# A change to a kernel

A Trainium2 kernel in raw Bass. Each change is traced through the code before it is run; then its result is given, and at the end why.

## The inputs

From the reference program:

~~~python
D_MODEL = 1024
BATCH = 1
SEQ = 512
DEPTH = 1
DEC_BATCH = 8
DEC_SEQ = 4
PAST_LEN = 1024
PAGE_SIZE = 128
D_A = D_MODEL // 2
G_A = 4
C_G = D_A // G_A
CHUNK = 128
HEAD_DIM = 64
H_G = 8
GROUPS = ((128, 1), (512, 4), (2048, 16))
N_GROUPS = 3
N_HEADS_B = H_G * N_GROUPS
D_QKV = N_HEADS_B * HEAD_DIM
D_B_OUT = H_G * HEAD_DIM
N_KEYS = 129
SUB_BLOCK = 128
ROT_DIM = HEAD_DIM // 4
ROPE_THETA = 500000.0
D_FF = 4 * D_MODEL
D_PLE = 256
D_IN = 2 * D_A + 3 * D_QKV + 2 * D_MODEL
EPS = 1e-6
NEG = -1e30
kernel_name = "gated_gmlp_dilated_attn_decoder_step"
_drawn_inputs = setup_inputs
def setup_inputs(seed: int = 0) -> dict:
    key = jax.random.key(seed)
    ks = jax.random.split(key, 32)
    f32 = jnp.float32
    def nrm(k, shape, scale=1.0):
        return jax.random.normal(k, shape, f32) * scale
    def gain(k, shape):
        return 1.0 + 0.05 * jax.random.normal(k, shape, f32)
    out = {
        "x_prompt": nrm(ks[0], (BATCH, SEQ, D_MODEL)),
        "x_sample": nrm(ks[1], (DEC_BATCH, DEC_SEQ, D_MODEL)),
        "p_prompt": nrm(ks[2], (DEPTH, BATCH, SEQ, D_PLE)),
        "p_sample": nrm(ks[3], (DEPTH, DEC_BATCH, DEC_SEQ, D_PLE)),
        "cache_kv_w128": nrm(ks[4], (DEPTH, DEC_BATCH, 2, min(GROUPS[0][0], PAST_LEN), H_G, HEAD_DIM)),
        "cache_kv_w512": nrm(ks[5], (DEPTH, DEC_BATCH, 2, min(GROUPS[1][0], PAST_LEN), H_G, HEAD_DIM)),
        "cache_kv_w2048": nrm(ks[6], (DEPTH, DEC_BATCH, 2, min(GROUPS[2][0], PAST_LEN), H_G, HEAD_DIM)),
        "g_mix": gain(ks[7], (DEPTH, D_MODEL)),
        "w_in": nrm(ks[8], (DEPTH, D_MODEL, D_IN), D_MODEL ** -0.5),
        "g_v": gain(ks[9], (DEPTH, D_A)),
        "w_s": nrm(ks[10], (DEPTH, G_A, CHUNK, CHUNK), CHUNK ** -0.5),
        "b_s": 1.0 + 0.1 * nrm(ks[11], (DEPTH, G_A, CHUNK)),
        "g_q": gain(ks[12], (DEPTH, HEAD_DIM)),
        "g_k": gain(ks[13], (DEPTH, HEAD_DIM)),
        "w_oa": nrm(ks[14], (DEPTH, D_A, D_MODEL), D_A ** -0.5),
        "w_ob": nrm(ks[15], (DEPTH, D_B_OUT, D_MODEL), D_B_OUT ** -0.5),
        "w_o": nrm(ks[16], (DEPTH, D_MODEL, D_MODEL), D_MODEL ** -0.5),
        "g_ffn": gain(ks[17], (DEPTH, D_MODEL)),
        "w_ff1": nrm(ks[18], (DEPTH, D_MODEL, D_FF), D_MODEL ** -0.5),
        "w_ff2": nrm(ks[19], (DEPTH, D_FF, D_MODEL), D_FF ** -0.5),
        "g_ple": gain(ks[20], (DEPTH, D_MODEL)),
        "w_ple_gate": nrm(ks[21], (DEPTH, D_MODEL, D_MODEL), D_MODEL ** -0.5),
        "w_ple_proj": nrm(ks[22], (DEPTH, D_PLE, D_MODEL), D_PLE ** -0.5),
    }
    return out
def setup_inputs(seed=0):
    import zlib
    import numpy as np
    out = dict(_drawn_inputs(seed))
    spreads = {}
    factors = {'g_q': 8.0, 'g_ple': 23.658}
    for name, (base, spread) in spreads.items():
        noise = np.random.default_rng([zlib.crc32(name.encode()), seed]).standard_normal(out[name].shape)
        drawn = base * np.exp(spread * noise) if base else spread * noise
        out[name] = __import__('jax').numpy.asarray(drawn.astype(out[name].dtype))
    for name, factor in factors.items():
        out[name] = (out[name] * factor).astype(out[name].dtype)
    return out
~~~

## The kernel

This version passes the check below. Parts that the changes do not touch are left out, as marked.

~~~python
import numpy as np
import concourse.bass as bass
from concourse import mybir
from contextlib import ExitStack
F32, F32R, BF16 = mybir.dt.float32, mybir.dt.float32r, mybir.dt.bfloat16
ALU, ACT, AX = mybir.AluOpType, mybir.ActivationFunctionType, mybir.AxisListType
D, SEQ, NB, T = 1024, 512, 8, 4
NS = NB * T
NT = SEQ + NS
HALF = NT // 2
H, HD, NG = 8, 64, 3
WIN = (128, 512, 1024)
# ... lines 13 to 18 left out
PANELS = []
# ... lines 20 to 26 left out
P_FF = len(PANELS)
# ... lines 28 to 38 left out
UNIT = {}
# ... lines 40 to 53 left out
def zc(u):
    return sum(STAGED[:u + 1]) + max(0, u + 1 - U_FF)
# ... lines 56 to 63 left out
MIXED = [PANELS.index(("wo", 0, i)) for i in (2, 3)]
# ... lines 65 to 68 left out
def first_unit(p):
    return UNIT["wo", 2 * PANELS[p][2]] if p in MIXED else U_FF + 2 * (p - P_FF)
# ... lines 71 to 115 left out
def late_split(s):
    _, kind, _, _, sub = UNITS[s]
    return sub == 0 and (kind in NATURAL or kind == "oa")
def stores_heads(u):
    _, kind, g, _, sub = UNITS[u]
# ... lines 121 to 218 left out
def build(nc, t):
    ctx = ExitStack()
    with ctx:
        base = (nc.sbuf_base + 31) // 32 * 32
        A_H = 0
        A_W = A_H + 2 * KD * NT * 4
# ... lines 225 to 239 left out
        h_hi = sb("h_hi", [128, KD, NT], F32R, A_H)
        h_lo = sb("h_lo", [128, KD, NT], F32R, A_H + KD * NT * 4)
        w_raw = sb("w_raw", [128, 2, 1024], F32, A_W)
        w_hi = sb("w_hi", [128, 2, 2048], F32R, A_W + 8192)
        w_lo = sb("w_lo", [128, 2, 2048], F32R, A_W + 8192 + 16384)
# ... lines 245 to 295 left out
        A_K = at
        identb = sb("identb", [128, 128], BF16, A_K)
        masks = sb("masks", [128, 5, 128], BF16, A_K + 256)
        ident = sb("ident", [128, 128], F32, A_K + 1792)
# ... lines 300 to 337 left out
        psSO = pb("psSO", [128, 2, 512])
        psS, psO = psSO[:, 0], psSO[:, 1]
        def sem(name):
# ... lines 341 to 346 stand in the diff
        sq_ready, ssq_ready, rstd_ready = sem("sq_ready"), sem("ssq_ready"), sem("rstd_ready")
        lo_rows = sem("lo_rows")
        fin_ready = sem("fin_ready")
        fin_stored = [sem("fin_stored0"), sem("fin_stored1"), sem("heads_stored")]
        gelu_arg, gelu_tanh = sem("gelu_arg"), sem("gelu_tanh")
        v_stored = [[sem(f"v_stored{g}_{i}") for i in range(2)] for g in range(NG)]
        vn_stored, v_residues = [sem(f"vn_stored{g}") for g in range(NG)], [sem(f"v_residues{i}") for i in range(2)]
        t_ready, t_out, s_ready, max_ready = sem("t_ready"), sem("t_out"), sem("s_ready"), sem("max_ready")
        mask_written = sem("mask_written")
        exp_done, pv_ready, o_out = sem("exp_done"), sem("pv_ready"), sem("o_out")
        o_moved = sem("o_moved")
        chunk_landed = [sem(f"chunk_landed{r}") for r in range(RING)]
        late_landed = [sem(f"late_landed{r}") for r in range(RING)]
        q_landed, keys_used, values_used = sem("q_landed"), sem("keys_used"), sem("values_used")
        cache_copied = sem("cache_copied")
        MERGED = {UNIT["ob", m]: m for m in range(KD)}
        smp_masked, smp_exp, smp_den = sem("smp_masked"), sem("smp_exp"), sem("smp_den")
        top_row, top_all, top_exp, den_all, acc_ready = sem("top_row"), sem("top_all"), sem("top_exp"), sem("den_all"), sem("acc_ready")
        va_sq, va_rstd, va_done, va_stored = sem("va_sq"), sem("va_rstd"), sem("va_done"), sem("va_stored")
        mix_done, ab_hi, ab_lo = sem("mix_done"), sem("ab_hi"), sem("ab_lo")
        al_arg, al_exp, b_ready = sem("al_arg"), sem("al_exp"), sem("b_ready")
        ws_in, ws_done, ws_rows = sem("ws_in"), sem("ws_done"), sem("ws_rows")
        ident_in, g_row_in, g_spread, x_tile_in = sem("ident_in"), sem("g_row_in"), sem("g_spread"), [sem(f"x_tile_in{a}") for a in range(5)]
        const_in, const2_in, x_sq, x_rstd, x_scaled = sem("const_in"), sem("const2_in"), sem("x_sq"), sem("x_rstd"), sem("x_scaled")
        xt_ready = sem("xt_ready")
        h_hi_done, h_lo_done = sem("h_hi_done"), sem("h_lo_done")
        x2_in, p_in = sem("x2_in"), sem("p_in")
        x_gained, xc_summed, xc_hi_done, xc_lo_done = sem("x_gained"), sem("xc_summed"), sem("xc_hi_done"), sem("xc_lo_done")
        w_summed, part_out = sem("w_summed"), sem("part_out")
        half_ready, half_z, half_x = sem("half_ready"), sem("half_z"), sem("half_x")
        xsq, ss_done, hid_hi, hid_lo = sem("xsq"), sem("ss_done"), sem("hid_hi"), sem("hid_lo")
        n_sum, n_ms, n_pow, n_diag, gate_tanh = (sem("n_sum"), sem("n_ms"), sem("n_pow"), sem("n_diag"), sem("gate_tanh"))
        zeroed, y_nat, y_stored = sem("zeroed"), sem("y_nat"), sem("y_stored")
        dve_step, pool_step, act_step = sem("dve_step"), sem("pool_step"), sem("act_step")
        def wview(p, hh, j=None):
# ... lines 382 to 449 left out
        def x_bank(a, half):
            return psT[:, half] if a in (0, 3) else (psS, psO)[half][:]
# ... lines 452 to 466 left out
        def _(sp):
            def load_panel(p):
                q = raw_before(p)
                j = (p - P_FF) // FF_PANELS if P_FF <= p < P_PG else None
                for hh in range(2):
                    if q is not None:
                        sp.wait_ge(w_lo_done, SPLITS[q] + (4 - hh if seven(q) else hh + 1))
# ... lines 474 to 479 left out
                    nk = 1024 // (256 if p >= P_FF else COLS.get(PANELS[p][0], 256))
                    dst = raw(p, hh) if p >= P_FF or p in MIXED else w_raw[:, hh].rearrange("p (k n) -> p k n", k=nk)
                    sp.dma_start(dst, wview((p - P_FF) % FF_PANELS if j is not None else p, hh, j)).then_inc(w_landed[raw_set(p)][hh], 16)
# ... lines 483 to 492 left out
            def load_queries(g):
# ... lines 494 to 496 left out
                src = q_rows[g].rearrange("(b t) f -> b t f", t=T)
                for tt in range(T):
# ... lines 499 to 504 stand in the diff
            sp.dma_start(xs[:], t["x_sample"]).then_inc(x_tile_in[4], 16)
            for dst, name in ((identb, "c_identb"), (cs, "c_rot"), (masks, "c_masks"), (tril, "c_tril"), (kmask, "c_kmask")):
# ... lines 507 to 563 left out
            for m0, m1 in ((0, 4), (4, 7), (7, 8)):
                cols = slice(128 * m0, 128 * m1)
# ... lines 566 to 580 left out
        def _(act):
# ... lines 582 to 586 left out
            def split_hi(pp, r, free):
                for hh in range(2):
                    act.wait_ge(w_landed[0][hh], (pp + 1) * 16)
                    if hh == 0 and free is not None:
                        act.wait_ge(unit_ready, free)
                    nc.scalar.copy(w_hi[:, r, hh * 1024:(hh + 1) * 1024], w_raw[:, hh]).then_inc(w_hi_done, 1)
# ... lines 593 to 595 left out
            def raw_hi(p, hh):
                act.wait_ge(w_landed[raw_set(p)][hh], raw_loads(p) * 16)
                pair_hi(p, hh, 0 if seven(p) else hh)
            def one_hi(p):
                n = SEVENS.index(p)
                act.wait_ge(w_landed[raw_set(p)][0], raw_loads(p) * 16)
                if p in MIXED:
                    act.wait_ge(t_ready, TINDEX[("xs",)] + 1)
                if n >= 2:
                    act.wait_ge(unit_ready, READY[SEVENS[n - 2], "p1"])
                nc.scalar.copy(one_place(p)[0], raw(p, 0)[:, :, 0:128]).then_inc(w_hi_done, 1)
            def sums_hi(p, hh, n):
                act.wait_ge(w_summed, 4 * SEVENS.index(p) + 4)
                pair_hi(p, hh, n)
# ... lines 610 to 641 left out
            def evacuate(u):
# ... lines 643 to 652 left out
                if kind in ("k", "q", "va"):
                    r = stage_slot(u)
                    if sub == 2:
                        nc.scalar.copy(sq[0:NS, r, 256:512], gm[NS:2 * NS, u % 3, 0:256]).then_inc(lo_rows, 1)
                    else:
                        if kind == "va":
                            nc.scalar.activation(sq[:, r, 0:n], src, ACT.Square, scale=GELU_A ** 0.5).then_inc(sq_ready, 1)
                        nc.scalar.copy(z[:, r, 0:n], src).then_inc(unit_out, 1)
# ... lines 661 to 663 left out
                elif kind == "u":
                    r = stage_slot(u)
                    nc.scalar.activation(two(sq[:, r]), src, ACT.Square, scale=GELU_A ** 0.5).then_inc(sq_ready, 1)
                    nc.scalar.copy(two(z[:, r]), src).then_inc(unit_out, 1)
                elif kind == "v":
# ... lines 669 to 674 left out
                    else:
                        nc.scalar.copy(Sn[0:NS], gm[NS:2 * NS, u % 3, 0:256]).then_inc(lo_rows, 1)
                    if sub < 2:
                        act.wait_ge(unit_out, u + 1)
                    cols = slice(256 * i, 256 * i + 256)
                    if sub < 2 and g > 0:
                        for x in range(2 * sub, 2 * sub + 2):
                            dst = t[f"kvp{g}"][1, 128 * x:128 * x + 128, cols].rearrange("p (h d) -> p h d", h=4)
                            act.dma_start(dst, V[g % 2][:, x, 4 * i:4 * i + 4, 0:HD]).then_inc(v_stored[g][i], 16)
                    elif sub == 1:
                        dst = t["kvp0"][1, :, cols].rearrange("i (h d) -> i h d", h=4)
                        act.dma_start(dst, V[0][:, 3, 4 * i:4 * i + 4, 0:HD]).then_inc(v_stored[g][i], 16)
                elif kind in ("ga", "gb"):
                    if kind == "ga":
# ... lines 689 to 693 left out
                        if m == 4:
                            act.wait_ge(z_used, zc(UNIT["oa", 3]))
# ... lines 696 to 700 left out
                            act.wait_ge(t_ready, TINDEX[("bt", 3)] + 1)
                        out = thb[:, m]
                    nc.scalar.activation(two(out), src, ACT.Tanh, scale=0.5).then_inc(unit_out, 1)
                elif kind == "pj":
                    if sub == 0:
                        act.wait_ge(h_lo_done, HP)
                    nc.scalar.copy(two(proj[:, sub]), src).then_inc(unit_out, 1)
                else:
                    r = stage_slot(u)
                    nc.scalar.copy(two(z[:, r]), src).then_inc(unit_out, 1)
                if kind == "wo":
# ... lines 712 to 717 stand in the diff
                act.wait_ge(gelu_arg, GELU.index(u) + 1)
                r = (zc(u) - 1) % 2
                rows, n = (128, NT) if kind == "u" else (128, 512) if sub < 2 else (NS, 256)
                nc.scalar.activation(sq[0:rows, r, 0:n], sq[0:rows, r, 0:n], ACT.Tanh, scale=GELU_B).then_inc(gelu_tanh, 1)
            def square_samples(u):
                r = (zc(u) - 1) % 2
                act.wait_ge(unit_out, u + 1)
                if summed_by_act(u):
                    square_heads(u, slice(NS, 2 * NS), slice(NS, 2 * NS), z[0:NS, r, 0:256], 4, r)
# ... lines 727 to 729 left out
            def merged_hi(m):
                act.wait_ge(z_used, zc(UNIT["ob", m]))
                nc.scalar.mul(h_hi[:, m], mA[:, m], 0.5).then_inc(h_hi_done, 1)
            def square_x(m, n, zu):
                act.wait_ge(z_used, zu)
                if n >= 2:
                    act.wait_ge(ss_done, n - 1)
                if n == 4:
                    act.wait_ge(h_lo_done, HP + 3)
                nc.scalar.activation((sqf if 4 <= n < KD else sq)[:, m % 2], xT[:, m], ACT.Square).then_inc(xsq, 1)
            def mixed_hi(n):
                x, src, scale = ((2, 0, 0.5), (0, 1, 0.5), (1, 1, -0.5), (3, 1, 0.5))[n]
                act.wait_ge(xc_summed, n + 1)
                nc.scalar.mul(tc_hi[x][:], xc_sum[src][:], scale).then_inc(xc_hi_done, 1)
# ... lines 744 to 750 stand in the diff
                    part(p, 1)
# ... lines 752 to 761 stand in the diff
                    part(p, 1)
                    part(p, 2)
# ... lines 764 to 771 stand in the diff
                    act.wait_ge(w_lo_done, SPLITS[ff_panel(NFF - 1, 5)] + 2)
                nc.scalar.activation(h_hi[:, m], xT[:, m], ACT.Copy, scale=gcol[:, n + 1, m:m + 1]).then_inc(h_hi_done, 1)
            def take_transposes(job):
# ... lines 775 to 778 left out
                if kind == "qk":
# ... lines 780 to 784 left out
                    if g:
                        dst = (qT if qk == "q" else kT)[g % 2][:, 2 * i:2 * i + 2].rearrange("p c (a n) -> p c a n", a=4)
                        nc.scalar.copy(dst[:, :, :, 64 * sub:64 * sub + 64],
                                       src.rearrange("p (c n a) -> p c a n", c=2, a=4)).then_inc(t_out, 1)
                    else:
                        nc.scalar.copy(dst, src.rearrange("p (c n) -> p c n", c=2)).then_inc(t_out, 1)
                    if qk == "k":
                        act.wait_ge(fin_ready, kqn(u) + 1)
                        f = fin[:, sub]
                        cols = slice(256 * i, 256 * i + 256)
                        done = fin_stored[sub]
                        if g == 0:
                            if sub == 1:
                                act.dma_start(t["kvp0"][0, :, cols], f[:, 256:512]).then_inc(done, 16)
# ... lines 799 to 801 left out
                elif kind == "pt":
# ... lines 803 to 806 left out
                    nc.scalar.copy(PT[:, j % 2, c0:512], src[:, c0:512]).then_inc(t_out, 1)
                elif kind == "ws":
                    nc.scalar.copy(wsT[:], src.rearrange("p (g n) -> p g n", g=4)).then_inc(t_out, 1)
                elif kind == "m1":
                    nc.scalar.copy(mt, src[0:H, 0:128]).then_inc(t_out, 1)
                elif kind == "m2":
                    nc.scalar.copy(sm[:, 5], src[:, 0:H]).then_inc(t_out, 1)
                elif kind == "ds":
                    nc.scalar.copy(sm[:, 6], src[:, 0:H]).then_inc(t_out, 1)
                elif kind == "sb":
                    v = src[:, 0:4 * NS].rearrange("p (c n) -> p c n", c=4)
                    nc.scalar.copy(x2_hi[:, 4:8, SEQ:NT], v).then_inc(ab_hi, 1)
                    nc.scalar.copy(sq[:, 0, 0:4 * NS], src[:, 0:4 * NS]).then_inc(t_out, 1)
                elif kind == "mix":
                    g = job[1]
                    act.wait_ge(z_used, zc(UNIT["u", 3]))
                    if g >= 1:
                        act.wait_ge(mix_done, g)
                    nc.scalar.copy(sq[:, (g + 1) % 2, 0:SEQ], src).then_inc(t_out, 1)
                elif kind == "mixs":
                    act.wait_ge(z_used, zc(UNIT["u", 3]))
                    nc.scalar.copy(sq[:, 0, 0:4 * NS], src[:, 0:4 * NS]).then_inc(t_out, 1)
                elif kind == "bt":
# ... lines 830 to 833 left out
                    nc.scalar.copy(sq[:, c % 2, 0:SEQ], src).then_inc(t_out, 1)
                elif kind == "x":
                    k = job[1]
                    nc.scalar.copy(xT[:, k, 0:SEQ], src).then_inc(t_out, 1)
                elif kind == "xs":
                    nc.scalar.copy(xT[:, :, SEQ:NT], src[:, 0:KD * NS].rearrange("p (k n) -> p k n", k=KD)).then_inc(t_out, 1)
                elif kind == "p":
                    k = job[1]
                    act.wait_ge(z_used, zc(UNIT["ob", 7]))
                    nc.scalar.copy(pT_hi[:, k, 0:SEQ], src).then_inc(h_hi_done, 1)
                    nc.scalar.copy(sqf[:, k, 0:SEQ], src).then_inc(t_out, 1)
                elif kind == "ps":
                    act.wait_ge(h_lo_done, HP + 2)
                    v = src[:, 0:2 * NS].rearrange("p (k n) -> p k n", k=2)
                    nc.scalar.copy(pT_hi[:, :, SEQ:NT], v).then_inc(h_hi_done, 1)
                    nc.scalar.copy(sqf[:, 0, 0:2 * NS].rearrange("p (k n) -> p k n", k=2), v).then_inc(t_out, 1)
            def take_output(j):
# ... lines 851 to 861 left out
                nc.scalar.copy(dst, psO[:, 0:W * n].rearrange("p (a d) -> p a d", d=W)).then_inc(o_out, 1)
            def store_sample_heads(u):
# ... lines 864 to 866 left out
                cols = slice(256 * i, 256 * i + 256)
                dst = t[f"kvs{g}"][:, 0, WIN[g] - T:WIN[g], cols] if qk == "k" else q_rows[g, :, cols]
                act.dma_start(dst, fs).then_inc(fin_stored[2], 16)
            def square_tile(a):
                rows = 128 if a < 4 else NS
                act.wait_ge(x_tile_in[a], 16)
# ... lines 873 to 899 stand in the diff
                nc.scalar.copy(hs[x][:, :, 0:NS], v[:, 4 * x:4 * x + 4]).then_inc(h_hi_done, 1)
            nc.scalar.copy(h_hi[:, :, SEQ:NT], v).then_inc(h_hi_done, KD - 2)
            for s in range(SLOTS):
                p, kind, g, i, sub = UNITS[s]
                if p in MIXED:
# ... lines 905 to 907 left out
                    square_samples(s - 1)
                if s >= 2 and UNITS[s - 2][1] in ("k", "q") and UNITS[s - 2][4] == 2:
                    store_sample_heads(s - 2)
# ... lines 911 to 919 stand in the diff
                    sums_hi(MIXED[0], 1, 1)
                if s - 1 in MERGED:
                    merged_hi(MERGED[s - 1])
                if s == UNIT["wo", 0]:
# ... lines 924 to 937 stand in the diff
                    gained_hi(0, sub, zc(UNIT["wo", sub]))
                for job in TJOBS.get(s, []):
                    take_transposes(job)
# ... lines 941 to 969 left out
                if s == 62:
                    act.wait_ge(t_ready, TINDEX[("qk", UNIT["k", (2, 1, 1)])] + 1)
                    act.wait_ge(fin_stored[0], FIN_STORES[0])
                    act.wait_ge(fin_stored[1], FIN_STORES[1])
                    act.wait_ge(z_used, zc(59))
# ... lines 975 to 986 left out
                if s == 65:
                    act.wait_ge(s_ready, SINDEX[("piece", 31)] + 1)
                    for g_ in range(4):
                        act.wait_ge(mix_done, g_ + 2)
                        nc.scalar.copy(x2_hi[:, g_], uT[:, g_]).then_inc(ab_hi, 1)
            def take_y(m):
                n = TINDEX[("y", m)]
                act.wait_ge(t_ready, n + 1)
                if m < KD - 1:
                    nc.scalar.copy(xs[:, 128 * m:128 * m + 128], psO[0:NS, 0:128]).then_inc(y_nat, 1)
# ... lines 997 to 1073 left out
            for i in range(4):
# ... lines 1075 to 1077 left out
                for sub in range(2):
# ... lines 1079 to 1081 left out
                    if m == KD - 1:
                        for half in range(2):
                            act.wait_ge(half_z, half + 1)
                            cols = slice(half * HALF, (half + 1) * HALF)
                            nc.scalar.activation(z[:, r, cols], z[:, r, cols], ACT.Tanh, scale=0.5).then_inc(gate_tanh, 1)
# ... lines 1087 to 1093 left out
        def _(pe):
# ... lines 1095 to 1102 left out
            def between(u, g, groups):
# ... lines 1104 to 1111 left out
                if 0 < u < SLOTS and u != UNIT["wo", 0]:
                    n_steps = len(STEPS[u - 1])
                    for n in range(n_steps):
                        at = groups - 1 if STEPS[u - 1][n] == ("transposes", ("m1",)) else max(1, (n + 1) * groups // (n_steps + 1))
# ... lines 1116 to 1122 stand in the diff
                p, kind, g, i, sub = UNITS[u]
                r, n = p % 2, 256
                if u >= 3:
                    pe.wait_ge(unit_out, u - 2)
                for x in range(2 if sub < 2 else 1):
                    for k in range(KD):
# ... lines 1129 to 1132 left out
                        if sub < 2:
                            tile = slice(128 * (2 * sub + x), 128 * (2 * sub + x) + 128)
                            lh, ll = h_hi[:, k, tile], h_lo[:, k, tile]
                            out = gm[:, u % 3, n * x:n * x + n]
                        wh, wl = w_hi[:, r, k * n:k * n + n], w_lo[:, r, k * n:k * n + n]
# ... lines 1138 to 1390 left out
            def y_transposes(m):
                if m < KD - 1:
                    pe.wait_ge(z_used, zc(U_PG + m))
                n = TINDEX[("y", m)]
                pe.wait_ge(t_out, n - 1)
                for a in range(4):
                    if m == KD - 1 and a % 2 == 0:
                        pe.wait_ge(half_x, a // 2 + 1)
                    nc.tensor.transpose(psT[:, n % 2, 128 * a:128 * a + 128], xT[:, m, 128 * a:128 * a + 128], ident[:])
                if m >= 1:
                    pe.wait_ge(y_nat, m)
                nc.tensor.transpose(psO[0:NS, 0:128], xT[:, m, SEQ:NT], ident[:]).then_inc(t_ready, 1)
            def busy(n):
# ... lines 1404 to 1415 stand in the diff
            for s in range(SLOTS):
                if s == UNIT["wo", 0]:
                    for n in range(len(STEPS[s - 1])):
                        small_step(s - 1, n)
                if UNITS[s][0] in MIXED:
# ... lines 1421 to 1424 left out
                if s == UNIT["pj", 3]:
                    norm_sum(0)
            def weights_in(p):
                pe.wait_ge(w_hi_done, SPLITS[p] + 2)
                pe.wait_ge(w_lo_done, SPLITS[p] + 2)
                return PAIRS[p] // 2 % 2
            def early_and_late(p, early):
                j, u = (p - P_FF) // FF_PANELS, U_FF + 2 * (p - P_FF)
                r = PAIRS[p] // 2 % 2
                for k0, k1 in ((0, early), (early, KD)):
                    for sub in range(2):
                        if k0 == 0:
                            pair_free(u + sub)
                        for k in range(k0, k1):
                            if sub == 0:
                                if k % 4 == 0:
                                    pe.wait_ge(w_lo_done, SPLITS[p] + k // 4 + 1)
# ... lines 1442 to 1469 left out
            for i in range(4):
                r = weights_in(P_PG + i)
                for sub in range(2):
# ... lines 1473 to 1478 left out
                    else:
                        block_unit(r, 256, 128 * sub, KD, banks(u), h_hi, h_lo, 0, wk, u)
# ... lines 1481 to 1484 left out
        def _(dve):
# ... lines 1486 to 1491 left out
            def split_lo(pp, r):
                for hh in range(2):
                    dve.wait_ge(w_hi_done, pp * 2 + (hh + 1))
# ... lines 1495 to 1504 stand in the diff
                vec.tensor_tensor(w_pair(w_lo, x).rearrange("p (k n) -> p k n", k=4), raw(p, hh),
                                  w_pair(w_hi, x).rearrange("p (k n) -> p k n", k=4).bitcast(F32), ALU.subtract).then_inc(w_lo_done, 1)
            def one_lo(p):
                hi, lo = one_place(p)
                dve.wait_ge(w_hi_done, SPLITS[p] + 1)
                vec.tensor_tensor(lo, raw(p, 0)[:, :, 0:128], hi.bitcast(F32), ALU.subtract).then_inc(w_lo_done, 1)
            def add_blocks(p, n):
                top, low = [[raw(p, hh)[:, :, 128 * m:128 * m + 128] for m in range(2)] for hh in range(2)]
                out, other = ((low[1], top[1]), (top[1], top[0]), (top[0], low[1]), (low[0], top[0]))[n]
                if n == 0:
                    dve.wait_ge(w_lo_done, SPLITS[p] + 2)
                else:
                    dve.wait_ge(w_summed, 4 * SEVENS.index(p) + n)
                vec.tensor_tensor(out, out, other, ALU.add).then_inc(w_summed, 1)
            def add_parts(p, m):
                u = first_unit(p) + m
                dve.wait_ge(unit_ready, READY[p, ("p3", "p7")[m]])
# ... lines 1522 to 1528 stand in the diff
                else:
                    dve.wait_ge(z_used, j * FF_UNITS + zc(U_FF) - 1)
                vec.tensor_tensor(z[:, m].rearrange("p (n c) -> p n c", n=2), banks(u)[:, :, 0:HALF],
                                  sq[:, m].rearrange("p (n c) -> p n c", n=2), ALU.add).then_inc(unit_out, 1)
            def square_parts(p, m):
                dve.wait_ge(unit_out, U_FF + 2 * (p - P_FF) + m + 1)
                vec.scalar_tensor_tensor(out=z[:, m], in0=z[:, m], scalar=0.0, in1=z[:, m], op0=(ALU.max, ALU.min)[m],
                                         op1=ALU.mult).then_inc(z_used, 1)
            def squares_lo(p, m):
                j, uu = divmod(2 * (p - P_FF) + m, FF_UNITS)
                dve.wait_ge(z_used, j * FF_UNITS + (zc(U_FF) + uu))
                dve.wait_ge(hid_hi, j * KD + (uu + 1))
                vec.tensor_tensor(x2_lo[:, uu], z[:, m], x2_hi[:, uu].bitcast(F32), ALU.subtract).then_inc(hid_lo, 1)
            def add_to_mixed(p, m):
                dve.wait_ge(unit_out, first_unit(p) + m + 1)
                x = xT[:, 2 * PANELS[p][2] + m]
                vec.tensor_tensor(x, x, z[:, m], (ALU.add, ALU.subtract)[m]).then_inc(z_used, 1)
            def mixed_slot(s):
                p = UNITS[s][0]
                if s == first_unit(MIXED[0]):
                    pair_lo(p, 0, 2)
                    one_lo(p + 1)
                    pair_lo(p + 1, 1, 0)
                    for n in range(4):
                        add_blocks(p + 1, n)
# ... lines 1554 to 1570 stand in the diff
                top, low = mA[:, 0:4], mA[:, 4:8]
                out, in0, in1, op = ((0, low[:, :, second], top[:, :, second], ALU.subtract),
                                     (1, top[:, :, first], top[:, :, second], ALU.subtract),
                                     (1, xc_sum[1][:], low[:, :, second], ALU.add),
                                     (1, xc_sum[1][:], low[:, :, first], ALU.subtract))[n]
                dve.wait_ge(z_used, zc(UNIT["ob", 7]))
# ... lines 1577 to 1580 left out
            def mixed_lo(n):
                x, src, scale = ((2, 0, 0.5), (0, 1, 0.5), (1, 1, -0.5), (3, 1, 0.5))[n]
                dve.wait_ge(xc_summed, n + 1)
                dve.wait_ge(xc_hi_done, n + 1)
                vec.scalar_tensor_tensor(out=tc_lo[x][:], in0=xc_sum[src][:], scalar=scale, in1=tc_hi[x][:].bitcast(F32), op0=ALU.mult,
                                         op1=ALU.subtract).then_inc(xc_lo_done, 1)
            def combine(n):
                first, second = slice(0, HALF), slice(HALF, NT)
                out, in0, in1, op = ((0, x_gain[1][:, :, second], x_gain[0][:, :, second], ALU.subtract),
                                     (1, x_gain[0][:, :, first], x_gain[0][:, :, second], ALU.subtract),
                                     (1, xc_sum[1][:], x_gain[1][:, :, second], ALU.add),
                                     (1, xc_sum[1][:], x_gain[1][:, :, first], ALU.subtract))[n]
# ... lines 1593 to 1597 left out
            def combined_lo(n):
# ... lines 1599 to 1601 left out
                vec.scalar_tensor_tensor(out=xc_lo[x][:], in0=xc_sum[src][:], scalar=scale, in1=xc_hi[x][:].bitcast(F32), op0=ALU.mult,
                                         op1=ALU.subtract).then_inc(xc_lo_done, 1)
# ... lines 1604 to 1611 left out
            def rotate_heads(u):
# ... lines 1613 to 1627 left out
                vec.tensor_tensor(f.rearrange("p (h d) -> p h d", d=HD), z[0:rows, r, 0:256 * nt].rearrange("p (h d) -> p h d", d=HD),
                                  bc(gain, 1, 4 * nt), ALU.mult).then_inc(z_used, 1)
# ... lines 1630 to 1746 left out
            def add_to_x(m, zslot):
                vec.tensor_tensor(xT[:, m], xT[:, m], z[:, zslot], ALU.add).then_inc(z_used, 1)
# ... lines 1749 to 1752 left out
            def norm_diagonals(n):
# ... lines 1754 to 1756 left out
                vec.tensor_scalar(sqf[0:NS, 0, SEQ:NT], ident[0:NS, 0:NS], st[0:NS, 0, 20:21], None, ALU.mult).then_inc(n_diag, 1)
# ... lines 1758 to 1763 left out
            def gained_lo(n, m):
                dve.wait_ge(h_hi_done, 3 * KD + 3 + n * KD + m + 1)
                vec.scalar_tensor_tensor(out=h_lo[:, m], in0=xT[:, m], scalar=gcol[:, n + 1, m:m + 1], in1=h_hi[:, m].bitcast(F32),
                                         op0=ALU.mult, op1=ALU.subtract).then_inc(h_lo_done, 1)
# ... lines 1768 to 1772 left out
            def low_gates():
                wait_values(dve, 2)
                for gg in range(4):
                    dve.wait_ge(ab_hi, gg + 1)
                    dve.wait_ge(mix_done, gg + 2)
                    vec.tensor_tensor(x2_lo[:, gg], uT[:, gg], x2_hi[:, gg].bitcast(F32), ALU.subtract).then_inc(ab_lo, 1)
# ... lines 1779 to 1783 left out
                                         op0=ALU.mult, op1=ALU.mult).then_inc(x_scaled, 1)
            def tile_half_lo(a, half):
                dve.wait_ge(h_hi_done, 2 * a + half + 1)
# ... lines 1787 to 1792 stand in the diff
            dve.wait_ge(g_spread, 2)
# ... lines 1794 to 1807 stand in the diff
                link(vec.tensor_tensor(hs[x][:, :, NS:2 * NS], v[:, 4 * x:4 * x + 4], hs[x][:, :, 0:NS].bitcast(F32), ALU.subtract))
            vec.tensor_tensor(h_lo[:, :, SEQ:NT], v, h_hi[:, :, SEQ:NT].bitcast(F32), ALU.subtract).then_inc(h_lo_done, 1)
            for s in range(SLOTS):
                p, kind, g, i, sub = UNITS[s]
                if p in MIXED:
# ... lines 1813 to 1817 left out
                    gelu_inner(s - 1)
                if s >= 1 and UNITS[s - 1][1] in ("va", "u"):
                    gelu_outer(s - 1)
# ... lines 1821 to 1837 stand in the diff
                    dve.wait_ge(va_rstd, 1)
                    dve.wait_ge(const2_in, CONSTS2)
                    for a in range(4):
# ... lines 1841 to 1844 left out
                if s == 64:
# ... lines 1846 to 1849 left out
                    for gg, m in enumerate((m0, m1, m2)):
                        last = vec.tensor_tensor(al[:, gg], mx[:], m, ALU.subtract)
# ... lines 1852 to 1881 left out
                if s in (77, 78):
                    for c in range(2 * (s - 77), 2 * (s - 77) + 2):
                        dve.wait_ge(t_out, TINDEX[("bt", c)] + 1)
                        vec.tensor_tensor(x2_lo[:, 4 + c, 0:SEQ].rearrange("p (i a) -> p a i", a=4),
                                          sq[:, c % 2, 0:SEQ].rearrange("p (a i) -> p a i", a=4),
                                          x2_hi[:, 4 + c, 0:SEQ].bitcast(F32).rearrange("p (i a) -> p a i", a=4),
                                          ALU.subtract).then_inc(ab_lo, 1)
# ... lines 1889 to 1894 left out
                if s == KEYS_END[2] + 4:
                    dve.wait_ge(t_out, TINDEX[("m2",)] + 1)
                    vec.tensor_tensor(sm[:, 5], sm[:, 0], sm[:, 5], ALU.subtract).then_inc(top_all, 1)
# ... lines 1898 to 1908 left out
                if s == VALUES_END + 3:
                    dve.wait_ge(t_out, TINDEX[("sb",)] + 1)
                    vec.tensor_tensor(x2_lo[:, 4:8, SEQ:NT], sq[:, 0, 0:4 * NS].rearrange("p (c n) -> p c n", c=4),
                                      x2_hi[:, 4:8, SEQ:NT].bitcast(F32), ALU.subtract).then_inc(ab_lo, 1)
# ... lines 1913 to 1918 left out
                if kind == "oa":
# ... lines 1920 to 1924 left out
                    vec.scalar_tensor_tensor(out=mA[:, m], in0=tha[:, m % 4], scalar=1.0, in1=z[:, r], op0=ALU.add,
                                             op1=ALU.mult).then_inc(z_used, 1)
                if s - 1 in MERGED:
                    m = MERGED[s - 1]
                    dve.wait_ge(h_hi_done, 2 * KD + m + 1)
                    vec.scalar_tensor_tensor(out=h_lo[:, m], in0=mA[:, m], scalar=0.5, in1=h_hi[:, m].bitcast(F32), op0=ALU.mult,
                                             op1=ALU.subtract).then_inc(h_lo_done, 1)
                if s == UNIT["wo", 0]:
                    combine_mixed(0)
                    combine_mixed(1)
                    mixed_lo(0)
                    mixed_lo(1)
                if s == UNIT["wo", 1]:
# ... lines 1938 to 1943 stand in the diff
                    link(vec.scalar_tensor_tensor(out=z[:, r], in0=thb[:, m], scalar=1.0, in1=z[:, r], op0=ALU.add, op1=ALU.mult))
                    dve.wait_ge(z_used, zc(s) - 1)
                    vec.tensor_tensor(mA[:, m], mA[:, m], z[:, r], ALU.add).then_inc(z_used, 1)
                if kind == "wo":
# ... lines 1948 to 1952 left out
                if s in (97, 98):
                    k = s - 97
                    dve.wait_ge(t_out, TINDEX[("p", k)] + 1)
                    dve.wait_ge(h_hi_done, 3 * KD + k + 1)
                    vec.tensor_tensor(pT_lo[:, k, 0:SEQ], sqf[:, k, 0:SEQ], pT_hi[:, k, 0:SEQ].bitcast(F32), ALU.subtract).then_inc(h_lo_done, 1)
                if s == 99:
                    dve.wait_ge(t_out, TINDEX[("ps",)] + 1)
                    dve.wait_ge(h_hi_done, 3 * KD + 3)
                    vec.tensor_tensor(pT_lo[:, :, SEQ:NT], sqf[:, 0, 0:2 * NS].rearrange("p (k n) -> p k n", k=2),
                                      pT_hi[:, :, SEQ:NT].bitcast(F32), ALU.subtract).then_inc(h_lo_done, 1)
                if kind == "pj":
# ... lines 1964 to 1973 left out
                    if s == KEYS_END[g_] + 1:
                        sum_weights(g_)
# ... lines 1976 to 1982 stand in the diff
                for n in CH_AT.get(s, [])[len(first):]:
                    (take_keys if CHUNKS[n][0] == "keys" else take_values)(n)
# ... lines 1985 to 1987 left out
            def hidden_unit(j, uu):
                dve.wait_ge(z_used, j * FF_UNITS + (zc(U_FF) + uu))
                dve.wait_ge(hid_hi, j * KD + (uu + 1))
                vec.tensor_tensor(x2_lo[:, uu], sqf[:, uu % 2], x2_hi[:, uu].bitcast(F32), ALU.subtract).then_inc(hid_lo, 1)
            def hidden_panel(p):
                j, q = divmod(p - P_FF, FF_PANELS)
                new, after = seven(p), seven(p + 1)
                if seven(p - 1) and not new:
                    add_parts(p - 1, 0)
                if new and not seven(p - 1):
                    pair_lo(p, 0, 2)
                if after:
                    one_lo(p + 1)
                else:
                    pair_lo(p + 1, 0, 0)
                if not new and not after:
                    pair_lo(p + 1, 1, 1)
# ... lines 2005 to 2071 left out
            def finish_half(half):
                m, u = KD - 1, U_PG + KD - 1
                r = (zc(u) - 1) % 2
                cols = slice(half * HALF, (half + 1) * HALF)
# ... lines 2076 to 2097 left out
        def _(pool):
# ... lines 2099 to 2151 left out
            for s in range(SLOTS):
                p, kind, g, i, sub = UNITS[s]
                if s >= 1 and UNITS[s - 1][1] == "v" and UNITS[s - 1][4] == 2:
                    _, _, vg, vi, _ = UNITS[s - 1]
                    pool.wait_ge(unit_out, s)
                    cols = slice(256 * vi, 256 * vi + 256)
# ... lines 2158 to 2215 left out
def constants():
# ... lines 2217 to 2220 left out
    before = np.where(k >= q, zero, no)
# ... lines 2222 to 2236 left out
    half = HD // 8
# ... lines 2238 to 2290 left out
~~~

## The check

Each version is built for the chip and then run in the instruction-level simulator with its race detector on. The run must end, and the outputs must be finite and agree with the reference within bounds. A version can fail by a data race, a semaphore race, a deadlock, NaN or inf, wrong values, a read of memory that it has not written, or a refusal by the build. The simulator fills memory that was never written with NaN and refuses most reads of bytes that still belong to an earlier tile. The race detector takes semaphore waits and drains, with what follows from them, as order. Queue order serves between TensorE's matmuls and transposes, except in the row-tile case below; on another engine it does not order a compute instruction's write after an earlier compute instruction's read, whatever the distance. It also counts as data races, when nothing orders them, two engines on one PSUM bank and 32-partition quadrant, reads included; two matmuls from different row tiles of one tiling mode into one bank and quadrant; and two Pool instructions in which different Q7 cores both read or both write the same 16 partitions, the cores being counted from each operand's start partition. A wait on an engine's compute instruction covers its earlier compute instructions. Most reads of SBUF or PSUM bytes last written under another tensor's name are refused, padding included.

## Change 1, to the kernel above

~~~diff
--- before.py
+++ after.py
@@ -341,6 +341,7 @@
             return ctx.enter_context(nc.semaphore(name))
         w_landed = [[sem(f"w_landed{x}{hh}") for hh in range(2)] for x in range(4)]
         w_hi_done, w_lo_done = sem("w_hi_done"), sem("w_lo_done")
+        first_hi_done, first_lo_done = sem("first_hi_done"), sem("first_lo_done")
         unit_ready, unit_out, z_used = sem("unit_ready"), sem("unit_out"), sem("z_used")
         gain_scaled = sem("gain_scaled")
         act_sums = sem("act_sums")
@@ -499,6 +500,7 @@
                     sp.dma_start(Qb[tt:128:T], bc(src[:, tt], 1, 4)).then_inc(q_landed, 16)
             for a in range(2):
                 sp.dma_start(xn[:, a], t["x_prompt"][128 * a:128 * a + 128]).then_inc(x_tile_in[a], 16)
+            sp.dma_start(ident[:], t["c_ident"]).then_inc(ident_in, 16)
             load_panel(0)
             for a in range(2, 4):
                 sp.dma_start(xn[:, a], t["x_prompt"][128 * a:128 * a + 128]).then_inc(x_tile_in[a], 16)
@@ -712,6 +714,10 @@
                     m = 2 * i + sub
                     if m == 0:
                         act.wait_ge(ab_lo, 9)
+                    if m == 1:
+                        mixed_hi(3)
+                    if m == 3:
+                        sums_hi(MIXED[0], 0, 2)
                     square_x(m, m, zc(u))
             def gelu_tanh_of(u):
                 _, kind, _, _, sub = UNITS[u]
@@ -744,7 +750,6 @@
             def mixed_slot(s):
                 p = UNITS[s][0]
                 if s == first_unit(MIXED[0]):
-                    sums_hi(p, 0, 2)
                     one_hi(p + 1)
                     part(p, 0)
                     raw_hi(p + 1, 1)
@@ -752,10 +757,10 @@
                     part(p, 2)
                 elif s == first_unit(MIXED[0]) + 1:
                     sums_hi(p + 1, 1, 1)
+                    sums_hi(p + 1, 0, 2)
                     part(p, 3)
                     square_x(4, 4, zc(UNIT["wo", 4]))
                 elif s == first_unit(MIXED[1]):
-                    sums_hi(p, 0, 2)
                     square_x(5, 5, zc(UNIT["wo", 5]))
                     part(p, 0)
                     raw_hi(p + 1, 0)
@@ -764,8 +769,7 @@
                 else:
                     raw_hi(p + 1, 1)
                     part(p, 3)
-                    square_x(6, 6, zc(UNIT["wo", 6]))
-                    square_x(7, 7, zc(UNIT["wo", 7]))
+                    raw_hi(P_FF, 0)
             def gained_hi(n, m, zu):
                 act.wait_ge(z_used, zu)
                 if n == 1 and m == 0:
@@ -873,27 +877,33 @@
                 src = xn[:, a] if a < 4 else xs[:]
                 nc.scalar.activation(junk[0:rows], src, ACT.Square, accum_out=st[0:rows, 0, a:a + 1]).then_inc(x_sq, 1)
                 act.wait_ge(x_sq, a + 1)
+            def tile_half_hi(a, half):
+                act.wait_ge(xt_ready, 2 * a + half + 1)
+                nc.scalar.copy(h_hi[:, 4 * half:4 * half + 4, 128 * a:128 * a + 128],
+                               x_bank(a, half).rearrange("p (k n) -> p k n", k=4)).then_inc(h_hi_done, 1)
             def tile_hi(a):
-                for half in range(2):
-                    act.wait_ge(xt_ready, 2 * a + half + 1)
-                    nc.scalar.copy(h_hi[:, 4 * half:4 * half + 4, 128 * a:128 * a + 128],
-                                   x_bank(a, half).rearrange("p (k n) -> p k n", k=4)).then_inc(h_hi_done, 1)
-            def first_hi(hh):
-                act.wait_ge(w_landed[0][hh], 16)
-                nc.scalar.copy(w_hi[:, 0, hh * 1024:(hh + 1) * 1024], w_raw[:, hh]).then_inc(w_hi_done, 1)
+                tile_half_hi(a, 0)
+                tile_half_hi(a, 1)
+            def first_hi(x):
+                act.wait_ge(w_landed[0][x // 2], 16)
+                nc.scalar.copy(w_hi[:, 0, 512 * x:512 * x + 512], w_raw[:, x // 2, 512 * (x % 2):512 * (x % 2) + 512]).then_inc(
+                    w_hi_done if x % 2 else first_hi_done, 1)
             act.dma_start(g_row[0:128:64], t["g_mix"].rearrange("(h n) -> h n", h=2)).then_inc(g_row_in, 16)
-            act.dma_start(ident[:], t["c_ident"]).then_inc(ident_in, 16)
             square_tile(0)
             square_tile(1)
             first_hi(0)
-            tile_hi(0)
+            tile_half_hi(0, 0)
             first_hi(1)
+            tile_half_hi(0, 1)
+            first_hi(2)
+            first_hi(3)
             tile_hi(1)
             square_tile(2)
             square_tile(3)
             square_tile(4)
             tile_hi(2)
             tile_hi(3)
+            split_hi(1, 1, None)
             act.wait_ge(xt_ready, 9)
             v = gm[:, 3, 0:KD * NS].rearrange("p (k n) -> p k n", k=KD)
             for x in range(2):
@@ -911,9 +921,7 @@
                 if s >= 1 and UNITS[s - 1][1] in ("va", "u"):
                     gelu_tanh_of(s - 1)
                 if s == UNIT["wo", 2]:
-                    one_hi(MIXED[0])
                     raw_hi(MIXED[0], 1)
-                    mixed_hi(3)
                 elif sub == 0 and not late_split(s) and kind != "pj":
                     split_hi(p + 1, (p + 1) % 2, panel_end(p - 1))
                 if s == UNIT["wo", 3]:
@@ -924,14 +932,18 @@
                     mixed_hi(0)
                     mixed_hi(1)
                 if s == UNIT["wo", 1]:
+                    one_hi(MIXED[0])
                     mixed_hi(2)
                 if s >= 1 and UNITS[s - 1][4] == 2 and UNITS[s - 1][1] == "v":
                     act.wait_ge(unit_out, s)
                 evacuate(s)
-                if late_split(s):
+                if late_split(s) and s:
                     split_hi(p + 1, (p + 1) % 2, panel_end(p - 1) if p >= 1 else None)
-                if kind == "pj" and sub in (0, 3):
-                    raw_hi(P_FF, sub // 3)
+                if (kind, sub) == ("pj", 0):
+                    square_x(6, 6, zc(UNIT["wo", 6]))
+                    square_x(7, 7, zc(UNIT["wo", 7]))
+                if (kind, sub) == ("pj", 3):
+                    raw_hi(P_FF, 1)
                 if kind == "pj":
                     if sub == 0:
                         act.wait_ge(unit_ready, READY[MIXED[1], "p7"])
@@ -1116,7 +1128,13 @@
                         if at == g + 1:
                             small_step(u - 1, n)
             def panel_split(p, n, k):
-                if k * n % 1024 == 0:
+                if p == 0 and k % 4 == 0:
+                    pe.wait_ge(first_hi_done, k // 4 + 1)
+                    pe.wait_ge(first_lo_done, k // 4 + 1)
+                elif p == 0 and k % 2 == 0:
+                    pe.wait_ge(w_hi_done, k // 4 + 1)
+                    pe.wait_ge(w_lo_done, k // 4 + 1)
+                elif k * n % 1024 == 0:
                     pe.wait_ge(w_hi_done, SPLITS[p] + k * n // 1024 + 1)
                     pe.wait_ge(w_lo_done, SPLITS[p] + k * n // 1024 + 1)
             def natural_unit(u):
@@ -1404,12 +1422,12 @@
                 for _ in range(n):
                     nc.tensor.matmul(gm[:, 0, 0:128], ones[:], ones[:], start=True, stop=True)
             pe.wait_ge(zeroed, 1)
-            busy(4)
+            busy(3)
             pe.wait_ge(g_row_in, 16)
             for half in range(2):
                 row = slice(64 * half, 64 * half + 1)
                 nc.tensor.matmul(gm[:, 2 + half, :], ones[row], g_row[row], start=True, stop=True).then_inc(g_spread, 1)
-            busy(5)
+            busy(4)
             pe.wait_ge(ident_in, 16)
             x_transposes(0)
             x_transposes(1)
@@ -1495,10 +1513,6 @@
                     cols = slice(hh * 1024, hh * 1024 + 1024)
                     vec.tensor_tensor(w_lo[:, r, cols], w_raw[:, hh], w_hi[:, r, cols].bitcast(F32),
                                       ALU.subtract).then_inc(w_lo_done, 1)
-            def first_lo(hh):
-                cols = slice(hh * 1024, hh * 1024 + 1024)
-                dve.wait_ge(w_hi_done, hh + 1)
-                vec.tensor_tensor(w_lo[:, 0, cols], w_raw[:, hh], w_hi[:, 0, cols].bitcast(F32), ALU.subtract).then_inc(w_lo_done, 1)
             def pair_lo(p, hh, n):
                 x = PAIRS[p] + n
                 dve.wait_ge(w_hi_done, SPLITS[p] + ((2, 3, 4)[n] if seven(p) else n + 1))
@@ -1522,7 +1536,7 @@
                 dve.wait_ge(part_out, 4 * SEVENS.index(p) + 3 + m)
                 j, uu = divmod(2 * (p - P_FF) + m, FF_UNITS)
                 if p in MIXED:
-                    dve.wait_ge(z_used, zc(first_unit(p)) - 1 + (m if p == MIXED[1] else 0))
+                    dve.wait_ge(z_used, zc(first_unit(p)) - 1)
                 elif uu >= 2:
                     dve.wait_ge(hid_hi, j * KD + uu - 1)
                     dve.wait_ge(hid_lo, j * KD + uu - 1)
@@ -1554,17 +1568,17 @@
                 elif s == first_unit(MIXED[0]) + 1:
                     add_parts(p, 0)
                     pair_lo(p + 1, 1, 1)
+                    pair_lo(p + 1, 0, 2)
                     add_to_mixed(p, 0)
                     add_parts(p, 1)
                     add_to_mixed(p, 1)
                 elif s == first_unit(MIXED[1]):
-                    pair_lo(p, 0, 2)
                     pair_lo(p + 1, 0, 0)
                 else:
                     add_parts(p, 0)
                     pair_lo(p + 1, 1, 1)
+                    add_parts(p, 1)
                     add_to_mixed(p, 0)
-                    add_parts(p, 1)
                     add_to_mixed(p, 1)
             def combine_mixed(n):
                 first, second = slice(0, HALF), slice(HALF, NT)
@@ -1787,6 +1801,11 @@
                 at = (slice(None), slice(4 * half, 4 * half + 4), slice(128 * a, 128 * a + 128))
                 vec.tensor_tensor(h_lo[at], x_bank(a, half).rearrange("p (k n) -> p k n", k=4), h_hi[at].bitcast(F32),
                                   ALU.subtract).then_inc(h_lo_done, 1)
+            def first_lo(x):
+                dve.wait_ge(w_hi_done if x % 2 else first_hi_done, x // 2 + 1)
+                cols = slice(512 * x, 512 * x + 512)
+                vec.tensor_tensor(w_lo[:, 0, cols], w_raw[:, x // 2, 512 * (x % 2):512 * (x % 2) + 512], w_hi[:, 0, cols].bitcast(F32),
+                                  ALU.subtract).then_inc(w_lo_done if x % 2 else first_lo_done, 1)
             def tile_lo(a):
                 for half in range(2):
                     tile_half_lo(a, half)
@@ -1794,14 +1813,18 @@
             scale_tile(0)
             scale_tile(1)
             first_lo(0)
-            tile_lo(0)
+            tile_half_lo(0, 0)
             first_lo(1)
+            tile_half_lo(0, 1)
+            first_lo(2)
+            first_lo(3)
             tile_lo(1)
             scale_tile(2)
             scale_tile(3)
             tile_lo(2)
             scale_tile(4)
             tile_lo(3)
+            split_lo(1, 1)
             dve.wait_ge(h_hi_done, 2 * KD)
             v = gm[:, 3, 0:KD * NS].rearrange("p (k n) -> p k n", k=KD)
             for x in range(2):
@@ -1821,17 +1844,14 @@
                 if s == 66:
                     low_gates()
                 if s == UNIT["wo", 2]:
-                    one_lo(MIXED[0])
                     pair_lo(MIXED[0], 1, 0)
-                    mixed_lo(3)
-                    add_blocks(MIXED[0], 0)
-                    add_blocks(MIXED[0], 1)
+                    for n in range(4):
+                        add_blocks(MIXED[0], n)
                 elif sub == 0 and not late_split(s) and kind != "pj":
                     split_lo(p + 1, (p + 1) % 2)
                 if s == UNIT["wo", 3]:
-                    add_blocks(MIXED[0], 2)
-                    add_blocks(MIXED[0], 3)
                     pair_lo(MIXED[0], 1, 1)
+                    mixed_lo(3)
                 if kind == "pj" and sub in (0, 5):
                     pair_lo(P_FF, sub // 5, sub // 5)
                 if s == 63:
@@ -1938,6 +1958,7 @@
                     combine_mixed(2)
                     mixed_lo(2)
                     combine_mixed(3)
+                    one_lo(MIXED[0])
                 if kind == "ob":
                     m, r = 4 * i + sub, (zc(s) - 1) % 2
                     dve.wait_ge(unit_out, s + 1)
@@ -1976,7 +1997,7 @@
                 first = CH_AT.get(s, [])[:1] if kind in ("k", "q") and sub < 2 else []
                 for n in first:
                     (take_keys if CHUNKS[n][0] == "keys" else take_values)(n)
-                if late_split(s):
+                if late_split(s) and s:
                     split_lo(p + 1, (p + 1) % 2)
                 if kind in ("k", "q") and sub < 2:
                     scale_heads(s)
~~~

### Trace

Step 1. The hunks, in order.
- New semaphores `first_hi_done` and `first_lo_done`.
- SP now loads `ident` (`ident_in` +16); the ACT load is removed.
- In the `wo` branch of `evacuate`, `mixed_hi(3)` comes at m == 1 and `sums_hi(MIXED[0], 0, 2)` at m == 3.
- ACT `mixed_slot`: `sums_hi(.., 0, 2)` comes earlier for both mixed panels. The last slot loses `square_x(6)` and `square_x(7)` and gains `raw_hi(P_FF, 0)`.
- ACT start: panel 0 is split in quarters, x tile 0 in halves, and `split_hi(1, 1, None)` comes before the slots.
- ACT slots: `one_hi(MIXED[0])` moves to `wo` 1. `square_x(6/7)` move after `evacuate` of `pj` 0.
- PE: `panel_split` waits by quarters for p == 0, and `busy` is shorter.
- DVE: `add_parts` loses `+ m` in its `z_used` wait for `MIXED[1]`, and `add_parts(p, 1)` now precedes `add_to_mixed(p, 0)`. `first_lo` is by quarters, `split_lo(1, 1)` is early, and `one_lo`, `add_blocks`, `mixed_lo(3)` and `pair_lo(.., 0, 2)` move.

Step 2. `ident`. One DMA adds 16 to `ident_in`, and PE waits for 16. The ACT copy of that load is gone, so the count stays 16. This closes.

Step 3. Do the quarters of panel 0 line up? Quarter x covers columns 512x to 512x+511, that is k = 2x and 2x+1 at n = 256.
- x = 0 raises `first_hi_done` to 1, x = 1 raises `w_hi_done` to 1, x = 2 raises `first_hi_done` to 2, and x = 3 raises `w_hi_done` to 2.
- DVE waits for `x // 2 + 1`, which is 1, 1, 2, 2 on the matching semaphore.
- PE waits at k = 0 and k = 4 for `first_*` 1 and 2, and at k = 2 and k = 6 for `w_*` 1 and 2.

Every quarter is waited for. The source `w_raw[:, x // 2, 512 * (x % 2) : ...]` holds the same columns, and `w_hi_done` still ends panel 0 at 2.

Step 4. Can panel 1 overwrite `w_raw` too early? SP waits for `w_lo_done` 1 for half 0. That increment belongs to `first_lo(1)`, which follows `first_lo(0)` on DVE and waits for `first_hi(1)`, so both readers of half 0 are covered. Half 1 is the same with count 2. `split_hi(1, 1, None)` waits for `w_landed` 32, and `split_lo(1, 1)` for `w_hi_done` 3 and 4. At slot 0, `late_split(s) and s` skips the old call, so the split runs once. The SP lines that place `load_panel(1)` are left out.

Step 5. Do the early ACT and DVE splits block the sample tile? `scale_tile(4)` precedes `split_lo(1, 1)` on DVE, so PE can transpose it. ACT merely reaches `xt_ready` 9 later. Printed lines give no cycle.

Step 6. `MIXED[0]`. The ACT order is `one_hi` at `wo` 1, `raw_hi(.., 1)` at `wo` 2, then `sums_hi(.., 1, 1)` and `sums_hi(.., 0, 2)` at `wo` 3. `w_hi_done` therefore climbs by 1, 2, 3, 4 above `SPLITS`, as `one_lo` (+1) and `pair_lo` (+2, +3, +4) expect. `add_blocks` n = 0 waits for `w_lo_done` at `SPLITS[p] + 2`, which covers `one_lo` and `pair_lo(.., 1, 0)` before raw blocks are changed. `one_hi` keeps its `t_ready` wait for `xs`.

Step 7. `mixed_hi(3)` waits for `xc_summed` 4. DVE raises that at `wo` 1 after `mixed_lo(2)`, which needs `xc_hi_done` 3 from ACT's `mixed_hi(2)`, issued before `evacuate`. No cycle arises. `mixed_lo(3)` still waits for `xc_hi_done` 4.

Step 8. `MIXED[1]`. `sums_hi(p + 1, 0, 2)` waits for `w_summed` 8, which DVE completes in the previous slot. DVE takes `pair_lo(p + 1, 0, 2)` before `add_parts(p, 1)`, and ACT raises its `w_hi_done` before `part(p, 3)`, so the two queues agree. The body of `pair_hi` is left out.

Step 9. Is `z` safe in the last mixed slot? `add_parts` 0 writes `z[:, 0]` and `add_parts` 1 writes `z[:, 1]`. Waiting for `zc(first_unit(p)) - 1` covers both `add_to_mixed` reads of `MIXED[0]`, so dropping `+ m` is needed for the new order and loses no reader of `z[:, 1]`.

Step 10. What left with `square_x(6)` and `square_x(7)`? Each begins `act.wait_ge(z_used, zu)`, with `zc(UNIT["wo", 6])` and `zc(UNIT["wo", 7])`. The second is met only by `add_to_mixed(MIXED[1], 1)`, which waits for `unit_out` from `add_parts(MIXED[1], 1)`. Before the change ACT passed that wait before `evacuate(pj 0)`, whose copy also does `.then_inc(unit_out, 1)`. Now the copy comes first.

Step 11. Does something else order that ACT increment after `add_parts(MIXED[1], 1)`? Let v be the index of `wo` 6. `add_parts` 0 takes `unit_out` to v+1, `add_parts` 1 to v+2, and `pj` 0 should make v+3. The DVE order is `add_parts(p, 0)`, `pair_lo(p + 1, 1, 1)`, `add_parts(p, 1)`. The weights of `pj` need that `pair_lo`, which covers `add_parts` 0 but not the later `add_parts` 1. ACT's `part(p, 3)` precedes `add_parts` 1 instead of following it. `raw_hi(P_FF, 0)` waits for a landed panel, and `pj` 0 in `evacuate` for `h_lo_done` HP; neither is raised by `add_parts` 1. The line waiting for `READY[MIXED[1], "p7"]` comes after the copy and concerns PE.

Step 12. Who can be misled? `add_to_mixed(MIXED[1], 1)` waits for `unit_out` v+2. With `add_parts` 0 at v+1 and ACT's `pj` 0 adding one, v+2 can be reached while `add_parts` 1 is still writing `z[:, 1]`. That is a wait different increments can meet. Elsewhere this is guarded: before `evacuate(s)` after a `v` sub 2 unit, ACT has `act.wait_ge(unit_out, s)`, so an explicit wait was wanted there, and none is printed for `pj` 0. The head of `evacuate` and the PE bank wait for `pj` are left out and could still order it.

Step 13. A second question is a deadlock: would PE take the square sums of 6 and 7 before `pj` 0? The body of `norm_sum`, which PE calls at `pj` 3, is left out, so this stays open.

Step 14. Weighing. The start-up split and the mixed sums count out. The sharpest place is `unit_out`, increased by ACT for `pj` 0 with its former `z_used` ordering moved behind it. The forecast is a semaphore race there, with doubt because two deciding pieces are unseen.

Verdict before the run: it fails with a semaphore race (chance of passing: 40 in 100).

### Result

The version failed with a semaphore race.

~~~text
SemaphoreRace: Activation (I-2441) increments semaphore 113:unit_out from 104 to 105 and is not ordered after DVE (I-13509)'s wait for it >= 104, which can be met by DVE (I-13505) (incremented it to 104) and also by this update: on hardware the wait may pass after either.
~~~

## Trying a fix

Step 12 found this fault: v is 102, the wait for 104 is `add_to_mixed(MIXED[1], 1)`, and the Activation update to 105 is the copy for `pj` 0. ACT must first wait for 104, which leaves `square_x(6)` and `square_x(7)` where the change put them.

~~~diff
--- before.py
+++ after.py
@@ -936,4 +936,6 @@
                     mixed_hi(2)
                 if s >= 1 and UNITS[s - 1][4] == 2 and UNITS[s - 1][1] == "v":
+                    act.wait_ge(unit_out, s)
+                if (kind, sub) == ("pj", 0):
                     act.wait_ge(unit_out, s)
                 evacuate(s)
~~~

At `pj` 0 the slot number is 104, so ACT's increment now follows the one from `add_parts(MIXED[1], 1)` that the DVE wait counts, and can no longer replace it. A deadlock is unlikely: `part(p, 3)` and the last `raw_hi(p + 1, 1)` already precede the new wait on ACT. What remains is a second fault in left-out lines, such as the PE order of the square sums or the reuse of a weight slot by `raw_hi(P_FF, 0)`. Chance of passing: 82 in 100.

The patched version passed the check.

The run confirms that the added `act.wait_ge(unit_out, s)` removes the race and that the version ends with agreeing outputs; it was not run on a chip. The patch gives up one overlap that change 1 allowed, the `pj` 0 copy beside `add_parts(MIXED[1], 1)`. Both squares stay where the change put them.

## Why change 1 failed

Settled rule: an increment that a `>=` wait does not count, but that could replace one it counts, must follow that wait or the increments it counts. Previously the `z_used` wait in `square_x(7, 7, zc(UNIT["wo", 7]))` gave the `pj` 0 copy that order.

Chip harm is unclear: the Trainium skill's Vector page says one intervening DVE op removed the stale same-engine read it measured, and `add_to_mixed(p, 0)` intervenes. Whether the early count is reachable, or misleads PE's bank waits, rests on unprinted lines.

The trace in hindsight. The forecast was right. Steps 10 to 12 decided it, and they hold: the moved `z_used` waits and the counts v+1, v+2 and v+3. Step 8's `w_summed` 8 rests on a `SEVENS` order that is not printed. Step 12 left the head of `evacuate` and PE's bank wait open; the message settles that nothing there supplied the missing order. Step 13's deadlock doubt is settled for the simulator: the patched version still takes `square_x` 6 and 7 after the `pj` 0 copy, and ends.

To carry over. When an instruction with a wait moves behind another on its engine, check whether that wait also ordered the other's increment of a semaphore that several engines raise. Compute the counts, and look for a pending wait that the freed increment could meet.
